# A change to a kernel

A Trainium2 kernel in raw Bass. Each change is traced through the code before it is run; then its result is given, and at the end why.

## The inputs

From the reference program:

~~~python
D_MODEL = 1024
BATCH = 1
SEQ = 256
DEPTH = 1
CHUNK = 64
RET_HEADS = 4
RET_HEAD_DIM = D_MODEL // 8
RET_WIDTH = RET_HEADS * RET_HEAD_DIM
POOL_WINDOWS = (2, 4, 8, 16)
POOL_GROUPS = len(POOL_WINDOWS)
POOL_GROUP_DIM = D_MODEL // 8
POOL_WIDTH = POOL_GROUPS * POOL_GROUP_DIM
MIX_WIDTH = RET_WIDTH + POOL_WIDTH
IN_WIDTH = 4 * RET_WIDTH + POOL_WIDTH
D_FF = ((8 * D_MODEL // 3 + 127) // 128) * 128
CONV_WIDTH = 3
ROPE_BASE = 10000.0
LN_EPS = 1e-5
RMS_EPS = 1e-6
DEEPNORM_ALPHA = (2.0 * DEPTH) ** 0.25
DEEPNORM_BETA = (8.0 * DEPTH) ** -0.25
Q_BLOCK = 128
HG_HEADS = 8
HG_DK = 128
HG_DV = D_MODEL // HG_HEADS
HG_KW = HG_HEADS * HG_DK
HG_VW = HG_HEADS * HG_DV
FOX_HEADS = 8
FOX_DH = 128
FOX_W = FOX_HEADS * FOX_DH
MEM_LEN = 256
MEM_HEADS = 4
MEM_DH = D_MODEL // MEM_HEADS
D_FF_2 = 2816
N_BRANCH = 2
EPS = 1e-6
IN_SPLITS = [HG_KW, HG_KW, HG_VW, HG_VW, FOX_W, FOX_W, FOX_W, FOX_HEADS, N_BRANCH * D_MODEL]
IN_COLS = sum(IN_SPLITS)
def setup_inputs(seed=0):
    out = dict(first_inputs(seed))
    for name, value in second_inputs(seed + 1).items():
        if name != "x":
            out[name + "_2"] = value
    return out
def setup_inputs(seed=0):
    import zlib
    import numpy as np
    out = dict(_drawn_inputs(seed))
    spreads = {}
    factors = {'conv_b': 8.0, 'b_gate_2': 8.0, 'ffn2_pre_g_2': 3.106, 'ffn2_post_g_2': 4.236}
    for name, (base, spread) in spreads.items():
        noise = np.random.default_rng([zlib.crc32(name.encode()), seed]).standard_normal(out[name].shape)
        drawn = base * np.exp(spread * noise) if base else spread * noise
        out[name] = __import__('jax').numpy.asarray(drawn.astype(out[name].dtype))
    for name, factor in factors.items():
        out[name] = (out[name] * factor).astype(out[name].dtype)
    return out
~~~

## The kernel

This version passes the check below. Parts that the changes do not touch are left out, as marked.

~~~python
from contextlib import ExitStack
import numpy as np
import concourse.bass as bass
from concourse import mybir
ALU = mybir.AluOpType
ACT = mybir.ActivationFunctionType
F32 = mybir.dt.float32
F32R = mybir.dt.float32r
BF16 = mybir.dt.bfloat16
U8 = mybir.dt.uint8
AX_X = mybir.AxisListType.X
P = 128
S = 256
TT = S // P
D = 1024
KC = D // P
NB = 512
# ... lines 18 to 21 left out
CHUNK = 64
WIDTHS = (2, 4, 8, 16)
HH = 8
HALF = HH // 2
MH = 4
ALPHA = 2.0 ** 0.25
# ... lines 28 to 35 stand in the diff
for _lv in LEVELS:
    MASK_AT[_lv] = MASKS
    MASKS += TT * HALF * (P // (2 * _lv))
ORDER = np.concatenate([np.arange(P)[::-1], np.arange(P, S)])
# ... lines 40 to 50 left out
BLOCKS = (("win1", 5), ("wout1", 2), ("up1", FB), ("down1", 0), ("upA", FB), ("downA", 0),
# ... lines 52 to 59 left out
HG_STEPS = tuple((hf, lv) for hf in range(2) for lv in (0, *LEVELS, 128))
HG_SLOT = {u: [] for u in range(36)}
for _n, _step in enumerate(HG_STEPS):
    _hf, _k = divmod(_n, len(HG_STEPS) // 2)
# ... lines 64 to 87 left out
def aux_plan():
    order, out, used = [], {}, [0] * 8
    def use(key, bank=None):
        n = len(order)
        bank = 4 + n % 4 if bank is None else bank
        order.append(key)
        out[key] = (n, bank, used[bank])
        used[bank] += 1
# ... lines 96 to 103 stand in the diff
    for g in range(2):
        use(("poolT", g))
    for h in range(RH):
        use(("rscore", h))
    for g in range(2):
        use(("pooly", g))
    for tt in range(TT):
        use(("rout", tt))
    splits("mixr", 2)
    splits("x1")
    for j in range(TOKEN_UP1):
        use(("convg", j), 6)
        use(("convv", j), 7)
    splits("f1")
    for j in range(FB):
        use(("hA", j), 4 + j % 2)
    splits("m2")
    for u in range(36):
        j, last = u // 2, u % 2 == 1
        if u == 3:
            use(("flogz", 0))
        if u == 4:
            use(("flog", 0))
        if u == 7:
            use(("flog", 1))
        if u >= 2 and last and WIN2[j - 1][0] in ("f", "q", "fq", "fk"):
            for g in range(2):
                use((WIN2[j - 1][0] + "T", 2 * ((j - 1) % 2) + g))
        for n in HG_SLOT[u]:
            hf, lv = HG_STEPS[n]
            for g in range(1 if lv else 2):
                use(("lv", hf, lv, g))
            if lv == 128:
                for tt in range(TT):
                    use(("hgo", hf, tt))
        if u in OA_SLOT:
            use(("oa", OA_SLOT[u]))
        for n in FOX_SLOT[u]:
            if n < HH:
                use(("fs", n))
            if 1 <= n < HH + 1:
                use(("fp", n - 1))
            if n >= 2:
                use(("fo", n - 2))
# ... lines 148 to 150 left out
    for key in MEM_ORDER:
        use(key)
    splits("f2")
    for j in range(FB):
        use(("hB", j), 4 + j % 2)
# ... lines 156 to 159 left out
PAIR = pair_plan()
AUX = aux_plan()
NS = {name: TT * n for n, name in enumerate(NORMS)}
NS["mix_half"] = NS["ret0"]
def build(nc, dram, out_dram):
    ctx = ExitStack()
    with ctx:
        nc_sem = {}
        def sem(name):
            if name not in nc_sem:
                nc_sem[name] = ctx.enter_context(nc.semaphore(name))
            return nc_sem[name]
# ... lines 172 to 174 left out
        def place(name, shape, dt, at):
            size = int(np.prod(shape[1:])) * {F32: 4, F32R: 4, BF16: 2, U8: 1}[dt]
            marks[name] = (at, at + size)
            assert base <= at and at + size <= top, (name, at, size, top)
            return nc.alloc_sbuf_tensor_at(name, shape, dt, offset=at)
        KB = 1024
        raw = place("raw", [P, SLOTS, 4 * NB], F32, base)
        rest = place("rest", [P, SLOTS, 4 * NB], F32R, base)
        high = place("high", [P, SLOTS, 4 * NB], F32R, base + 48 * KB)
        x = place("x", [P, TT, D], F32, base + 96 * KB)
        y = place("y", [P, TT, D], F32, base + 104 * KB)
        xt_high = place("xt_high", [P, KC, S], F32R, base + 112 * KB)
        xt_rest = place("xt_rest", [P, KC, S], F32R, base + 120 * KB)
# ... lines 188 to 205 left out
        area = -(-at // 256) * 256
        for name, shape, after in (("convw", [P, FC * 3], 0), ("convb", [P, FC], 288), ("pscale", [P, 4], 384),
                                   ("lbl", [P, 2, HH], 416), ("flb", [P, HH], 480), ("lb", [P, 4, HH], 512)):
            small[name] = place(name, shape, F32, area + 60 * KB + after)
        small["wgain"] = place("wgain", [P, 2, KC], F32, area + 64 * KB)
# ... lines 211 to 213 left out
        ht_rest = place("ht_rest", [P, FC, S], F32R, area + 22 * KB)
        gv = place("gv", [P, 2, TT, NB], F32, area + 44 * KB)
        conv = place("conv", [P, 2, 2, S], F32, area + 52 * KB)
# ... lines 217 to 222 stand in the diff
        rg = place("rg", [P, TT, NB], F32, area + 12 * KB)
        rp = place("rp", [P, TT, NB], F32, area + 16 * KB)
        ra = place("ra", [P, TT, NB], F32, area + 20 * KB)
# ... lines 226 to 269 left out
        wf_raw = place("wf_raw", [P, KC, HH], F32, area + 62 * KB)
        wf_parts = place("wf_parts", [P, KC, 2 * HH], F32R, area + 62 * KB + 256)
# ... lines 272 to 280 left out
        at_high = place("at_high", [P, KC, S], F32R, area + 38 * KB)
        at_rest = place("at_rest", [P, KC, S], F32R, area + 16 * KB)
# ... lines 283 to 285 left out
        mt_high = place("mt_high", [P, KC, S], F32R, area + 38 * KB)
        mt_rest = place("mt_rest", [P, KC, S], F32R, area + 16 * KB)
        mk_high = place("mk_high", [P, KC, S], F32R, area + 46 * KB)
        mk_rest = place("mk_rest", [P, KC, S], F32R, area)
        mq_high = place("mq_high", [P, KC, S], F32R, area + 54 * KB)
        mq_rest = place("mq_rest", [P, KC, S], F32R, area + 24 * KB)
# ... lines 292 to 303 left out
        unit_high, unit_rest, unit_used = sem("unit_high"), sem("unit_rest"), sem("unit_used")
        pair_taken = [sem(f"pair_taken{n}") for n in range(2)]
        aux_done = sem("aux_done")
        aux_taken = [None] * 4 + [sem(f"aux_taken{n}") for n in range(4, 8)]
# ... lines 308 to 314 stand in the diff
        roots_ready = sem("roots_ready")
        tile_done = sem("tile_done")
        x_ready = sem("x_ready")
# ... lines 318 to 323 left out
        root_count = {key: n + 1 for n, key in enumerate(ROOT_ORDER)}
        x_count = {name: 2 * TT * (n + 1) for n, name in
                   enumerate(("ln1", "ln2", "ffn1_post", "mix_post", "mem_post", "ffn2_post"))}
        normed_count = {name: 2 * TT * (n + 1) for n, name in
                        enumerate(("mix_pre", "mem_pre"))}
        def x_at(name, tt, q=1):
            return x_count[name] - 2 * TT + 2 * tt + q + 1
        def normed_at(name, tt, q=1):
# ... lines 332 to 354 left out
        def gain_of(u):
            for n, name in enumerate(("upA", "upB")):
# ... lines 357 to 362 left out
        def product_at(name, tt, n):
            before = sum(k for other, k in TILE_SIGNALS[:[o for o, _ in TILE_SIGNALS].index(name)])
            if name == "wout2":
                return (tile_done, before + 1) if tt == 0 else (unit_used, filled(name, 1))
            if tt == 0:
                return tile_done, before + n + 1
            if n == 1:
                return unit_used, filled(name, 1)
            return (tile_done, before + 3) if name.startswith("down") else (unit_used, filled(name, 1) - 1)
# ... lines 372 to 389 stand in the diff
                    sync.wait_ge(unit_used, u - SLOTS + 1)
                for dst, src in parts(raw[:, slot, :]):
                    sync.dma_start(dst, src).then_inc(unit_landed[slot], 16)
# ... lines 393 to 408 left out
            for name, k in BLOCKS:
                w = dram[{"win1": "w_in", "wout1": "w_out", "up1": "w_up", "down1": "w_down",
# ... lines 411 to 415 left out
                if name in HALVES:
                    for n, (j, half) in enumerate(HALF_ORDER[name]):
# ... lines 418 to 427 left out
                for j in range(k):
                    c0 = ({"win1": WIN1, "win2": WIN2}[name][j][1] if name.startswith("win") else
                          j * NB + {"mva": D, "mvb": D + NB}.get(name, 0))
                    if u + 2 * j == 0:
# ... lines 432 to 437 stand in the diff
                    if (tt, q) == (1, 1):
                        sync.wait_ge(sem("quarter_ready"), 2)
                    else:
# ... lines 441 to 444 left out
        def _(pool):
            pool.wait_ge(unit_landed[3], 32)
            for t, src in ((ropec, "c_ropec"), (ropes, "c_ropes")):
                pool.dma_start(t[:], dram[src]).then_inc(rope_landed, 16)
            for t, src in ((window, "c_window"), (decay, "c_decay"), (small["pscale"], "pool_scale")):
                pool.dma_start(t[:], dram[src]).then_inc(consts1_landed, 16)
            pool.dma_start(wpool[:, :, :], dram["w_pool"].rearrange("g c d -> c g d")).then_inc(consts1_landed, 16)
# ... lines 452 to 454 left out
            def rotate(j, dst):
                pool.wait_ge(pair_taken[j], taken("win1", j)[1])
# ... lines 457 to 459 left out
                for tt in range(TT):
                    c4 = ropec[:, tt, :].unsqueeze(1).to_broadcast([P, RH, P])
                    pool.tensor_tensor(d4[:, tt], s4[:, tt], c4, ALU.mult).then_inc(rotated, 1)
                    for half in range(2):
                        o = slice(half * 64, half * 64 + 64)
                        i = slice(64 - half * 64, 128 - half * 64)
# ... lines 466 to 470 left out
            for name, src in (("wgain", "ffn_pre"), ("convw", "conv_w"), ("convb", "conv_b"), ("causal", "c_causal")):
                pool.dma_start(small[name][:], dram[src]).then_inc(consts1_landed, 16)
            rotate(1, rk)
            pool.dma_start(small["lbl"][:, :, :], dram["hg_lb_logits_2"]).then_inc(consts2_landed, 16)
            pool.dma_start(small["flb"][:, :], dram["fox_f_bias_2"].partition_broadcast(P)).then_inc(consts2_landed, 16)
            pool.dma_start(wf_raw[:, :, :], dram["w_in_2"].rearrange("(k p) n -> p k n", p=P)
                           [:, :, FLOGIT:FLOGIT + HH]).then_inc(consts2_landed, 16)
            pool.dma_start(identb[:, :], dram["c_identb"]).then_inc(consts2_landed, 16)
            def clear_scores(hf):
                pool.memset(ha[:, :, :, :], 0.0).then_inc(sem("scores_clear"), 1)
            def cross_diff(hf):
                cr, b = small["crossref"][:, HALF * hf:HALF * hf + HALF], hb[:, hf, 1, :, :]
                e = he_cross[hf]
                last = lambda ap: ap.unsqueeze(2).to_broadcast([P, HALF, CHUNK])
                pool.tensor_tensor(cr, b[:, :, CHUNK], b[:, :, 0], ALU.add).then_inc(sem("cross_sum"), 1)
                pool.tensor_tensor(e[:, 1, :, 0:CHUNK], b[:, :, 0:CHUNK], last(b[:, :, 0]), ALU.subtract)
                pool.tensor_tensor(e[:, 0, :, CHUNK:P], hb[:, hf, 0, :, CHUNK:P], last(hb[:, hf, 0, :, CHUNK - 1]), ALU.add)
                pool.wait_ge(sem("cross_sum"), hf + 1)
                pool.tensor_tensor(e[:, 1, :, CHUNK:P], b[:, :, CHUNK:P], last(cr), ALU.subtract).then_inc(sem("cross_diff"), 1)
            def diff(n):
# ... lines 491 to 493 left out
                if lv == 64:
                    ref = grid(b, lv - 1, (HALF * P + 1, TT), (2 * lv, blocks), (0, lv))
                    ins = pool.tensor_tensor(key_tokens(e, HALF * P, lv), key_tokens(b, HALF * P, lv), ref, ALU.subtract)
                else:
                    every = lambda ap: grid(ap, 0, (HALF * P, TT), (2 * lv, blocks), (1, 2 * lv))
                    ref = grid(b, lv - 1, (HALF * P + 1, TT), (2 * lv, blocks), (0, 2 * lv))
                    ins = pool.tensor_tensor(every(e), every(b), ref, ALU.subtract)
                ins.then_inc(sem("level_diff"), 1)
            def differences(hf):
                first = HG_STEPS.index((hf, LEVELS[0]))
                for n in range(first, first + len(LEVELS)):
# ... lines 505 to 521 left out
            for n, name in enumerate(GAINS):
# ... lines 523 to 528 left out
                if name == "hg_norm":
                    pool.dma_start(levels32[:, :], dram["c_levels"]).then_inc(levels_landed, 16)
                    pool.dma_start(scanstart[:, :], dram["c_starts"]).then_inc(levels_landed, 16)
# ... lines 532 to 538 left out
        def _(pe):
            done = [0]
            def unit(u, products, between=None):
                slot = u % SLOTS
                pe.wait_ge(unit_rest, u + 1)
                for n, (sh, sr, c, out, first, last) in enumerate(products):
                    if between and n == len(products) // 2:
                        between()
                    wh, wr = high[:, slot, c:c + NB], rest[:, slot, c:c + NB]
# ... lines 548 to 550 left out
                mm.then_inc(unit_used, 1)
            def chunk_products(name, j, half, tt, th=xt_high, tr=xt_rest):
                n, _ = PAIR[name, j]
                if name == "wout1" and half == 0:
                    return [(pool_high[:, k, tt * P:(tt + 1) * P], pool_rest[:, k, tt * P:(tt + 1) * P], k * NB,
                             pair_of[n][:, tt, :], k == 0, False) for k in range(4)]
                at = HALVES.get(name, (0, 1))[half]
                return [(th[:, 4 * at + k, tt * P:(tt + 1) * P], tr[:, 4 * at + k, tt * P:(tt + 1) * P], k * NB,
                         pair_of[n][:, tt, :], half == 0 and k == 0, half == 1 and k == 3) for k in range(4)]
# ... lines 560 to 563 left out
            def half_block(name, j, half, th=xt_high, tr=xt_rest, between=None):
                if half == 0:
                    wait_pair(name, j)
                tiles = [chunk_products(name, j, half, tt, th, tr) for tt in range(TT)]
                unit(UNIT[name] + 2 * j + half, [tiles[tt][k] for k in range(4) for tt in range(TT)], between)
            def by_tiles(u, passes, before=None):
                for tt in range(TT):
                    for k, (n, products, signal) in enumerate(passes(tt)):
                        slot = (u + n) % SLOTS
                        if tt == 0:
                            pe.wait_ge(unit_rest, u + n + 1)
                        if before:
                            before(tt, k)
                        for sh, sr, c, out, first, last in products:
                            wh, wr = high[:, slot, c:c + NB], rest[:, slot, c:c + NB]
# ... lines 579 to 587 left out
            def first_units(name, key, src, ready):
# ... lines 589 to 598 left out
                by_tiles(UNIT[name], lambda tt: [(n, chunk_products(name, n // 2, n % 2, tt), unit_used if tt else None)
                                                 for n in range(LEAD)], before)
            def alternate(name, j, n, between=None):
                wait_pair(name, j)
                tiles = [chunk_products(name, j, 0, tt) for tt in range(TT)]
                unit(UNIT[name] + n, [tiles[tt][k] for k in range(4) for tt in range(TT)], between)
            def last_block(name, j):
                wait_pair(name, j)
                by_tiles(UNIT[name] + 2 * j, lambda tt: [(half, chunk_products(name, j, half, tt),
                                                          unit_used if tt else tile_done if half else None) for half in range(2)])
            def full_block(name, j, th=xt_high, tr=xt_rest):
# ... lines 610 to 614 left out
            def down(name, i, then=None):
                if i == 0:
                    pe.wait_ge(unit_rest, UNIT[name] + 1)
                    for n in (1, 0):
# ... lines 619 to 621 left out
                        for kc in range(2):
                            for tt in range(TT):
                                sh, sr, c, out, first, last = down_products(kc, tt, n)
                                wh, wr = high[:, UNIT[name] % SLOTS, c:c + NB], rest[:, UNIT[name] % SLOTS, c:c + NB]
                                pe.matmul(out, sh, wh, start=first, stop=False)
                                pe.matmul(out, sh, wr, start=False, stop=False)
                                mm = pe.matmul(out, sr, wh, start=False, stop=last)
                    mm.then_inc(unit_used, 1)
                elif i < FB - LEAD:
                    unit(UNIT[name] + i, [down_products(kc, tt, n) for kc in (2 * i, 2 * i + 1) for tt in range(TT) for n in range(2)])
                elif i == FB - 1:
                    start = FB - LEAD
                    def passes(tt):
                        for n in range(2):
                            for k in range(LEAD):
                                last = k == LEAD - 1
                                signal = unit_used if tt and n else tile_done if last else None
# ... lines 639 to 650 left out
            def wait_taken(*keys):
                for key in keys:
                    _, bank, used = AUX[key]
                    pe.wait_ge(aux_taken[bank], used + 1)
            def transposes(key, sources, then=None):
                out = aux(key)
                for n, src in enumerate(sources):
                    mm = pe.transpose(out[:, n * P:(n + 1) * P], src, ident[:, :])
                mm.then_inc(aux_done, 1)
            def token_groups(name, src, wait, kq=2):
                for g in range(TT * kq):
                    tt, q = divmod(g, kq)
                    wait(tt, q)
                    transposes((name, g), [src(tt, 4 * q + c) for c in range(4)])
            def from_x(tt, c):
                return x[:, tt, c * P:(c + 1) * P]
# ... lines 667 to 669 left out
                transposes((name, g), [src[:, tt, c * P:(c + 1) * P]
                                       for c in (2 * (g % 2), 2 * (g % 2) + 1) for tt in range(TT)])
            def warm(n):
# ... lines 673 to 716 stand in the diff
                    head_pairs("rT" + what, src, g)
            rotated_transposes(0, "q", rq)
            half_block("win1", 3, 0)
            rotated_transposes(1, "k", rk)
            pe.wait_ge(pair_taken[0], taken("win1", 2)[1])
# ... lines 722 to 731 left out
            half_block("win1", 3, 1)
# ... lines 733 to 738 left out
            half_block("win1", 4, 0)
# ... lines 740 to 747 left out
            pe.wait_ge(pair_taken[1], taken("win1", 3)[1])
# ... lines 749 to 759 left out
            half_block("win1", 4, 1)
# ... lines 761 to 768 left out
            def before(tt, k):
                if k == 1:
                    wait_taken(("mixr", tt))
                if tt == 1 and k == 2:
                    tile_transposes("x1", from_x, x1_ready, 0, (0,))
            by_tiles(UNIT["wout1"] + 1, lambda tt: [(k, chunk_products("wout1", (0, 0, 1)[k], int(k > 0), tt),
                                                     unit_used if tt else tile_done if k else None) for k in range(3)], before)
# ... lines 776 to 788 left out
            def feature_half(j, half):
# ... lines 790 to 799 left out
                pe.wait_ge(unit_rest, u + 1)
                for k in range(4):
                    th, tr = xt_high[:, 4 * half + k, :], xt_rest[:, 4 * half + k, :]
                    for g in range(2):
                        for c in range(2):
                            at = k * NB + g * 256 + c * P
                            wh, wr = high[:, slot, at:at + P], rest[:, slot, at:at + P]
# ... lines 807 to 810 left out
                mm.then_inc(unit_used, 1)
# ... lines 812 to 917 left out
            for u in range(36):
# ... lines 919 to 936 left out
                if u >= 2 and half == 1 and WIN2[j - 1][0] in ("f", "q", "fq", "fk"):
                    n, count = taken("win2", j - 1)
                    pe.wait_ge(pair_taken[n], count)
                    tiles = (1, 0) if WIN2[j - 1][0] in ("f", "q") else (0, 1)
# ... lines 941 to 953 left out
                for n in FOX_SLOT[u]:
                    if n == 0:
                        wait_taken(*((w + "T", g) for w in ("fq", "fk") for g in range(4)))
# ... lines 957 to 969 left out
            def feature_half(name, j, half, th, tr, between=None):
# ... lines 971 to 974 left out
                pe.wait_ge(unit_rest, u + 1)
                for k in range(4):
# ... lines 977 to 979 left out
                    for c in range(4):
                        at = k * NB + c * P
                        wh, wr = high[:, slot, at:at + P], rest[:, slot, at:at + P]
# ... lines 983 to 986 left out
                mm.then_inc(unit_used, 1)
# ... lines 988 to 1064 left out
        def _(act):
# ... lines 1066 to 1073 left out
            def split_to(n):
                while split[0] < min(n, UNIT["end"]):
                    u = split[0]
                    act.wait_ge(unit_landed[u % SLOTS], 32 * (u // SLOTS + (u % SLOTS > 1)))
                    if u >= SLOTS:
                        act.wait_ge(unit_used, u - SLOTS + 1)
                    c = slice(0, 4 * NB)
                    g = gain_of(u)
                    if g is None:
                        act.activation(high[:, u % SLOTS, c], raw[:, u % SLOTS, c], ACT.Copy).then_inc(unit_high, 1)
# ... lines 1084 to 1091 left out
            def aux(key):
                n, bank, _ = AUX[key]
                act.wait_ge(aux_done, n + 1)
                return ps[:, bank, :]
            def group_to_high(key, dst):
                src = aux(key)
                if len(dst.shape) == 3:
                    src = src.rearrange("p (k n) -> p k n", k=dst.shape[1])
                act.activation(dst, src, ACT.Copy).then_inc(group_high, 1)
            def tile_groups(name, tt, dst=xt_high):
                for q in range(2):
                    group_to_high((name, 2 * tt + q), dst[:, 4 * q:4 * q + 4, tt * P:(tt + 1) * P])
            def token_groups(name, dst=xt_high):
                for tt in range(TT):
                    tile_groups(name, tt, dst)
            def take(key, dst, **how):
                _, bank, _ = AUX[key]
# ... lines 1109 to 1113 left out
                act.activation(dst, src, ACT.Copy, **how).then_inc(aux_taken[bank], 1)
            def block_values(name, j):
                act.wait_ge(unit_used, filled(name, j))
                return pair_of[taken(name, j)[0]]
            def take_block(name, j, dst, func=ACT.Copy, **how):
                n, _ = taken(name, j)
# ... lines 1120 to 1164 left out
                step(act.activation(y[:, tt, NB:D], pair_of[1][:, tt, :], ACT.Square, scale=D ** -0.5,
                                    accum_out=sums[:, c:c + 1]))
                settle()
                roots_of(sums[:, c:c + 1], "mix_post", tt, 1, partsum[:, 1, tt:tt + 1])
# ... lines 1169 to 1174 stand in the diff
            def lead_high(k):
                u, n = divmod(k, 4)
# ... lines 1177 to 1196 stand in the diff
                split_to(UNIT["win1"] + 2 * j + 4)
                take_block("win1", j, dst)
            for g in range(2):
                take(("rTq", g), rqT[:, 2 * g:2 * g + 2, :])
            split_to(UNIT["win1"] + 9)
# ... lines 1202 to 1205 left out
            split_to(UNIT["win1"] + 10)
            take_block("win1", 3, rv[:, :, :])
            split_to(UNIT["wout1"] + 3)
            for g in range(2):
                out = aux(("pooly", g))
                for c in range(2):
                    ins = act.activation(pooly[:, 2 * g + c, :], out[:, c * S:(c + 1) * S], ACT.Copy,
# ... lines 1213 to 1218 left out
                act.activation(pool_high[:, 2 * g:2 * g + 2, :], pooly[:, 2 * g:2 * g + 2, :], ACT.Copy)\
# ... lines 1220 to 1224 left out
            take_block("win1", 4, rg[:, :, :], ACT.Silu)
            split_to(UNIT["up1"] + 1)
            for tt in range(TT):
                group_to_high(("mixr", tt), xt_high[:, 0:4, tt * P:(tt + 1) * P])
# ... lines 1229 to 1231 left out
            tile_groups("x1", 0)
            layer_root("ln1", 1)
            tile_groups("x1", 1)
            def conv_values(j):
                if j < TOKEN_UP1:
                    out = aux(("convg", j))
                else:
                    act.wait_ge(unit_used, filled("up1", j))
# ... lines 1240 to 1252 left out
                act.activation(ht_high[:, 2 * j:2 * j + 2, :], conv[:, j % 2, :, :], ACT.Copy)\
# ... lines 1254 to 1268 left out
            tile_groups("f1", 0)
# ... lines 1270 to 1296 left out
            act.activation(wf_high, wf_raw[:, :, :], ACT.Copy).then_inc(sem("wf_high"), 1)
# ... lines 1298 to 1341 left out
            for u in range(36):
# ... lines 1343 to 1349 left out
                if u == 3:
                    src = aux(("flogz", 0))[0:2 * HH, 0:S]
                    act.activation(flogz[:, :], src, ACT.Copy).then_inc(aux_taken[AUX["flogz", 0][1]], 1)
                if u == 4:
                    fox_log_sigmoids()
                if u == 8:
                    act.wait_ge(sem("fcum_ready"), 1)
                    for c0, w in ((0, P), (P, S)):
                        act.activation(fbias[0:FROWS, c0:c0 + w], fcum[:, 0:w], ACT.Copy).then_inc(sem("fcum_high"), 1)
# ... lines 1359 to 1410 left out
                for n in FOX_SLOT[u]:
                    if 1 <= n < HH + 1:
                        take(("fp", n - 1), fpT[:, (n - 1) % 2, :])
                    if n < HH:
                        act.wait_ge(sem("fox_max"), TT * (n + 1))
                        _, bank, _ = AUX["fs", n]
# ... lines 1417 to 1424 left out
            act.wait_ge(unit_used, UNIT["brA"])
            for g in range(4):
# ... lines 1427 to 1429 left out
                act.activation(xt_high[:, k, :], fo[:, k, :], ACT.Copy).then_inc(sem("fo_high"), 1)
# ... lines 1431 to 1462 left out
            def value_high(name, c):
                act.activation(mv_high[:, :, c:c + NB], block_values(name, 0), ACT.Copy).then_inc(sem("value_high"), 1)
# ... lines 1465 to 1469 left out
            def exponentials(h):
                act.wait_ge(sem("mem_max"), h + 1)
                _, bank, _ = AUX["ms", h]
# ... lines 1473 to 1522 left out
        def _(vec):
# ... lines 1524 to 1531 left out
            def split_to(n):
                while split[0] < min(n, UNIT["end"]):
# ... lines 1534 to 1538 left out
                    if g is None:
                        vec.tensor_tensor(rest[:, slot, c], raw[:, slot, c], high[:, slot, c].bitcast(F32),
                                          ALU.subtract).then_inc(unit_rest, 1)
                    else:
# ... lines 1543 to 1548 left out
                        ins.then_inc(unit_rest, 1)
                    split[0] += 1
            def aux(key):
                n, bank, _ = AUX[key]
# ... lines 1553 to 1556 left out
            def group_to_rest(key, dst_high, dst_rest):
                _, bank, _ = AUX[key]
# ... lines 1559 to 1561 left out
                vec.tensor_tensor(dst_rest, src, dst_high.bitcast(F32), ALU.subtract).then_inc(aux_taken[bank], 1)
            def tile_groups(name, tt, th=xt_high, tr=xt_rest, halves_=(0, 1)):
                for q in halves_:
                    at = (slice(None), slice(4 * q, 4 * q + 4), slice(tt * P, (tt + 1) * P))
                    group_to_rest((name, 2 * tt + q), th[at], tr[at])
# ... lines 1567 to 1569 left out
            def block_values(name, j):
                vec.wait_ge(unit_used, filled(name, j))
# ... lines 1572 to 1601 left out
            def post_norm(name, scale, tt, following=None):
                half_scaled(name, scale, tt, 1)
                r = recip_roots(name, tt)
                for n, c in enumerate(halves_of):
                    if tt == 1:
                        vec.wait_ge(pair_taken[n], PAIR[PRODUCT_OF[name], n][1] + 1)
                    if (name, tt, n) == ("ffn2_post", 1, 1):
                        for c in (slice(NB, D - NB // 2), slice(D - NB // 2, D)):
# ... lines 1610 to 1616 left out
            def mix_post_norm(tt):
                r, g = recip_roots("mix_post", tt), gain("mix_post")
                for n, c in enumerate(halves_of):
# ... lines 1620 to 1633 left out
            def fox_scale(h):
                _, bank, used = AUX["fs", h]
# ... lines 1636 to 1642 left out
            def half_stats(product, tt, n):
                c = slice(n * NB, (n + 1) * NB)
# ... lines 1645 to 1656 left out
            def layer_norm(name, tt):
                r, g, b = recip_roots(name, tt), gain(name + "_g"), gain(name + "_b")
                for q, c in enumerate(halves_of):
                    step(vec.scalar_tensor_tensor(y[:, tt, c], y[:, tt, c], meanvar[:, tt, 0:1], g[:, c], ALU.subtract, ALU.mult))
# ... lines 1661 to 1664 left out
            vec.memset(eps[:, 1:2], RMS_EPS).then_inc(eps_ready, 1)
            def lead_rest(k):
                u, n = divmod(k, 4)
                c = slice(n * NB, (n + 1) * NB)
# ... lines 1669 to 1685 stand in the diff
            vec.wait_ge(consts1_landed, 16 * CONSTS1)
            for h in range(RH):
                src = aux(("rscore", h))
                took(("rscore", h), vec.tensor_tensor(rsc[:, h, :], src[:, 0:384], decay[:, h, :], ALU.mult))
            split_to(UNIT["wout1"] + 3)
            for g in range(2):
                vec.wait_ge(sem("pool_high"), g + 1)
                k = slice(2 * g, 2 * g + 2)
                vec.tensor_tensor(pool_rest[:, k, :], pooly[:, k, :], pool_high[:, k, :].bitcast(F32), ALU.subtract)\
# ... lines 1695 to 1700 left out
            for tt in range(TT):
# ... lines 1702 to 1706 left out
                vec.wait_ge(pair_taken[0], taken("win1", 4)[1])
                vec.tensor_tensor(o, o, rg[:, tt, :], ALU.mult).then_inc(sem("ret_ready"), 1)
            split_to(UNIT["wout1"] + 4)
            for tt in range(TT):
# ... lines 1711 to 1716 stand in the diff
            layer_norm("ln1", 0)
            tile_groups("x1", 0, halves_=(0,))
            half_stats("wout1", 1, 0)
            tile_groups("x1", 0, halves_=(1,))
            half_stats("wout1", 1, 1)
            layer_norm("ln1", 1)
            tile_groups("x1", 1)
            def conv_values(j):
# ... lines 1725 to 1727 left out
                for tap, back in ((1, 1), (0, 2)):
                    for c in range(2):
                        w = small["convw"][:, 3 * (2 * j + c) + tap:3 * (2 * j + c) + tap + 1]
                        d, g = conv[:, j % 2, c, :], src[:, c, :]
                        for m in range(back):
                            first = d[:, P + m:P + m + 1]
                            step(vec.scalar_tensor_tensor(first, g[:, back - 1 - m:back - m], w, first, ALU.mult, ALU.add))
# ... lines 1735 to 1754 left out
                k = slice(2 * j, 2 * j + 2)
                vec.tensor_tensor(ht_rest[:, k, :], conv[:, j % 2, :, :], ht_high[:, k, :].bitcast(F32),
                                  ALU.subtract).then_inc(sem("ffn_rest"), 1)
# ... lines 1758 to 1770 left out
            tile_groups("f1", 0, halves_=(0,))
            half_stats("down1", 1, 0)
            tile_groups("f1", 0, halves_=(1,))
            half_stats("down1", 1, 1)
            layer_norm("ln2", 1)
            tile_groups("f1", 1)
            def ffn(u_name, d_name, h_name, pre, following):
                def hidden_rest(j):
                    k = slice(2 * j, 2 * j + 2)
# ... lines 1780 to 1815 left out
            vec.tensor_tensor(lbl[:, :, :], lbl[:, :, :], lb[:, 2, :].unsqueeze(1).to_broadcast([P, 2, HH]),
                              ALU.subtract).then_inc(sem("lb_shifted"), 1)
# ... lines 1818 to 1909 left out
            for u in range(36):
# ... lines 1911 to 1959 left out
                if half and j and WIN2[j - 1][0] == "f":
# ... lines 1961 to 1981 left out
                    last = HALF * P - 1
# ... lines 1983 to 2133 left out
            def normalise(h):
                _, bank, used = AUX["ms", h]
# ... lines 2136 to 2171 left out
            tile_groups("f2", 0, halves_=(0,))
            half_scaled("mem_post", 1.0, 1, 0)
            tile_groups("f2", 0, halves_=(1,))
            post_norm("mem_post", 1.0, 1)
            tile_groups("f2", 1)
# ... lines 2177 to 2181 left out
def constants():
# ... lines 2183 to 2186 left out
    causal = np.where(at[None, :, :] <= at.T[:, :, None], 0.0, NEG).astype(f32)
# ... lines 2188 to 2222 left out
def kernel(**inputs):
    import concourse.bacc as _bacc
    from concourse.bass_utils import run_bass_kernel_spmd as _run
# ... lines 2226 to 2231 stand in the diff
    bias = np.asarray(inputs["b_gate_2"])[0]
    laid["gain_gate0"], laid["gain_gate1"] = bias[:D], bias[D:]
    laid["fox_f_bias_2"] = np.asarray(inputs["fox_f_bias_2"])[0]
    laid["ffn_pre"] = np.stack([np.asarray(inputs[k])[0].reshape(KC, P).T for k in ("ffn1_pre_g_2", "ffn2_pre_g_2")], 1)
    laid["conv_w"] = np.asarray(inputs["conv_w"])[0].reshape(3, FC, P).transpose(2, 1, 0).reshape(P, FC * 3)
    laid["conv_b"] = np.asarray(inputs["conv_b"])[0].reshape(FC, P).T
    laid["pool_scale"] = np.asarray(inputs["pool_scale"])[0].reshape(RH, P).T
    laid["hg_lb_logits_2"] = np.asarray(inputs["hg_lb_logits_2"]).transpose(2, 0, 1)
    laid.update(constants())
    arrays, dram = {}, {}
    for name, a in laid.items():
        a = np.ascontiguousarray(a)
        arrays[f"in_{name}_dram"] = a
        dram[name] = nc.dram_tensor(f"in_{name}_dram", a.shape, mybir.dt.from_np(a.dtype), kind="ExternalInput").ap()
    out = nc.dram_tensor("out_0_dram", (S, D), F32, kind="ExternalOutput").ap()
    build(nc, dram, out)
    r = _run(nc, [arrays], core_ids=[0])
    return r.results[0]["out_0_dram"].reshape(1, S, D)[:, ORDER]
~~~

## The check

Each version is built for the chip and then run in the instruction-level simulator with its race detector on. The run must end, and the outputs must be finite and agree with the reference within bounds. A version can fail by a data race, a semaphore race, a deadlock, NaN or inf, wrong values, a read of memory that it has not written, or a refusal by the build. The simulator fills memory that was never written with NaN and refuses most reads of bytes that still belong to an earlier tile.

## Change 1, to the kernel above

~~~diff
--- before.py
+++ after.py
@@ -28,8 +28,9 @@
 LN_EPS, RMS_EPS = 1e-5, 1e-6
 SLOTS = 6
 LEAD = 3
-WARM = (6, 4)
+WARM = 7
 GSLOTS = 3
+XT_PARTS = ((0, 1), (1, 2), (2, 4), (4, 6), (6, 8))
 LEVELS = (1, 2, 4, 8, 16, 32, 64)
 MASK_AT = {0: 0}
 MASKS = P
@@ -96,8 +97,6 @@
     def splits(name, n=4):
         for g in range(n):
             use((name, g))
-    for g in (0, 2, 1, 3):
-        use(("x", g))
     for what in "qk":
         for g in range(2):
             use(("rT" + what, g))
@@ -217,6 +216,7 @@
         convs = place("convs", [P, 2, S], F32, area + 56 * KB)
         act_ = place("act", [P, 2, TT, 256], F32, area + 44 * KB)
         hid = place("hid", [P, 2, TT, 256], F32, area + 48 * KB)
+        xt_raw = place("xt_raw", [P, KC, S], F32, area)
         rq = place("rq", [P, TT, NB], F32, area)
         rk = place("rk", [P, TT, NB], F32, area + 4 * KB)
         rv = place("rv", [P, TT, NB], F32, area + 8 * KB)
@@ -308,7 +308,9 @@
         group_high = sem("group_high")
         gain_landed = [sem(f"gain_landed{n}") for n in range(GSLOTS)]
         consts1_landed, consts2_landed = sem("consts1_landed"), sem("consts2_landed")
-        ident_landed, x_landed = sem("ident_landed"), [sem(f"x_landed{g}") for g in range(4)]
+        ident_landed, x_landed = sem("ident_landed"), sem("x_landed")
+        xt_landed = [sem(f"xt_landed{n}") for n in range(len(XT_PARTS))]
+        xt_split = sem("xt_split")
         lead_landed = [sem(f"lead_landed{k}") for k in range(8)]
         mem_landed, out_stored, levels_landed = sem("mem_landed"), sem("out_stored"), sem("levels_landed")
         eps_ready = sem("eps_ready")
@@ -372,18 +374,17 @@
         block = ctx.enter_context(nc.Block())
         @block.sync
         def _(sync):
-            def load_x(tt, q):
-                c = slice(q * NB, (q + 1) * NB)
-                sync.dma_start(x[:, tt, c], dram["x"][tt * P:(tt + 1) * P, c]).then_inc(x_landed[2 * tt + q], 16)
-            load_x(0, 0)
+            def load_xt(n):
+                k0, k1 = XT_PARTS[n]
+                sync.dma_start(xt_raw[:, k0:k1, :], dram["x_t"].rearrange("(k p) t -> p k t", p=P)[:, k0:k1, :])\
+                    .then_inc(xt_landed[n], 16)
             def load_lead(w, c0):
                 for k in range(8):
                     unit, n = divmod(k, 4)
                     sync.dma_start(raw[:, unit, n * NB:(n + 1) * NB], w[k * P:(k + 1) * P, c0:c0 + NB]).then_inc(lead_landed[k], 16)
-                    if k == 3:
-                        load_x(1, 0)
-                        load_x(0, 1)
-                        load_x(1, 1)
+                    for part, (k0, _) in enumerate(XT_PARTS):
+                        if part and k0 == k + 1:
+                            load_xt(part)
             def load(u, parts):
                 slot = u % SLOTS
                 if u >= SLOTS:
@@ -432,6 +433,8 @@
                         load_lead(w, c0)
                     else:
                         load_block((u + 2 * j, u + 2 * j + 1), w, c0)
+                if name == "win1":
+                    sync.dma_start(x[:, :, :], dram["x"].rearrange("(t p) c -> p t c", p=P)).then_inc(x_landed, 16)
             for tt in range(TT):
                 for q in range(2):
                     c = slice(q * NB, (q + 1) * NB) if (tt, q) != (1, 1) else slice(D - NB // 2, D)
@@ -673,44 +676,30 @@
                 for _ in range(n):
                     pe.matmul(ps[:, 7, :], warmth[:, 0:P], warmth[:, :], start=True, stop=True)
             pe.wait_ge(sem("warm_ready"), 1)
-            warm(WARM[0])
-            pe.wait_ge(ident_landed, 16)
-            def input_transposes(g):
-                pe.wait_ge(x_landed[g], 16)
-                transposes(("x", g), [from_x(g // 2, 4 * (g % 2) + c) for c in range(4)])
-            input_transposes(0)
-            warm(WARM[1])
-            wait_taken(("x", 0))
-            for tt in range(TT):
-                for k, (sh, sr, c, out, first, last) in enumerate(chunk_products("win1", 0, 0, tt)):
-                    if tt == 0:
-                        pe.wait_ge(*((sem("lead_rest"), k + 1) if k < 3 else (unit_rest, 1)))
-                    if (tt, k) == (0, 2):
-                        input_transposes(2)
-                    if (tt, k) == (0, 3):
-                        input_transposes(1)
-                    if (tt, k) == (1, 0):
-                        wait_taken(("x", 2))
-                    if (tt, k) == (1, 1):
-                        input_transposes(3)
-                    wh, wr = high[:, 0, c:c + NB], rest[:, 0, c:c + NB]
-                    pe.matmul(out, sh, wh, start=first, stop=False)
+            warm(WARM)
+            for k in range(KC):
+                unit_, n = divmod(k, 4)
+                if k == 0:
+                    pe.wait_ge(xt_split, 1)
+                    pe.wait_ge(sem("lead_high"), 1)
+                for tt in range(TT):
+                    sh, _, c, out, first, _ = chunk_products("win1", 0, unit_, tt)[n]
+                    if k == 0:
+                        pe.matmul(out, sh, high[:, unit_, c:c + NB], start=first, stop=False)
+                pe.wait_ge(*((sem("lead_rest"), 3 * unit_ + n + 1) if n < 3 else (unit_rest, unit_ + 1)))
+                pe.wait_ge(xt_split, 2 * [p for p, (k0, k1) in enumerate(XT_PARTS) if k0 <= k < k1][0] + 2)
+                for tt in range(TT):
+                    sh, sr, c, out, first, last = chunk_products("win1", 0, unit_, tt)[n]
+                    wh, wr = high[:, unit_, c:c + NB], rest[:, unit_, c:c + NB]
+                    if k:
+                        pe.matmul(out, sh, wh, start=first, stop=False)
                     pe.matmul(out, sh, wr, start=False, stop=False)
                     mm = pe.matmul(out, sr, wh, start=False, stop=last)
-            mm.then_inc(unit_used, 1)
-            wait_taken(("x", 1), ("x", 3))
-            tiles = [chunk_products("win1", 0, 1, tt) for tt in range(TT)]
-            for k in range(4):
-                pe.wait_ge(*((sem("lead_rest"), k + 4) if k < 3 else (unit_rest, 2)))
-                for tt in range(TT):
-                    sh, sr, c, out, first, last = tiles[tt][k]
-                    wh, wr = high[:, 1, c:c + NB], rest[:, 1, c:c + NB]
-                    pe.matmul(out, sh, wh, start=first, stop=False)
-                    pe.matmul(out, sh, wr, start=False, stop=False)
-                    mm = pe.matmul(out, sr, wh, start=False, stop=last)
-            mm.then_inc(unit_used, 1)
+                if n == 3:
+                    mm.then_inc(unit_used, 1)
             full_block("win1", 1)
             full_block("win1", 2)
+            pe.wait_ge(ident_landed, 16)
             def rotated_transposes(n, what, src):
                 pe.wait_ge(sem("rope_done"), n + 1)
                 for g in range(2):
@@ -1169,6 +1158,7 @@
             def layer_root(name, tt):
                 act.wait_ge(sem("var_ready"), x_at(name, tt) // 2)
                 roots_of(meanvar[:, tt, 1:2], name, tt, 1, eps[:, 0:1])
+            act.dma_start(xt_raw[:, 0, :], dram["x_t"][0:P, :]).then_inc(xt_landed[0], 16)
             act.dma_start(small["ident"][:, :], dram["c_ident"]).then_inc(ident_landed, 16)
             act.wait_ge(eps_ready, 2)
             step(act.activation(partsum[:, 0, :], eps[:, 0:2], ACT.Copy))
@@ -1177,20 +1167,21 @@
                 c = slice(n * NB, (n + 1) * NB)
                 act.wait_ge(lead_landed[k], 16)
                 act.activation(high[:, u, c], raw[:, u, c], ACT.Copy).then_inc(sem("lead_high") if n < 3 else unit_high, 1)
-            def input_high(g):
-                tt, q = divmod(g, 2)
-                group_to_high(("x", g), xt_high[:, 4 * q:4 * q + 4, tt * P:(tt + 1) * P])
+            def input_high(n):
+                k0, k1 = XT_PARTS[n]
+                act.wait_ge(xt_landed[n], 16)
+                act.activation(xt_high[:, k0:k1, :], xt_raw[:, k0:k1, :], ACT.Copy).then_inc(xt_split, 1)
             lead_high(0)
-            input_high(0)
             lead_high(1)
+            input_high(1)
             lead_high(2)
+            input_high(2)
             lead_high(3)
-            input_high(2)
             lead_high(4)
-            input_high(1)
+            input_high(3)
             lead_high(5)
-            input_high(3)
             lead_high(6)
+            input_high(4)
             lead_high(7)
             split[0] = 2
             for j, dst in enumerate((stage[:, 0, :, :], stage[:, 1, :, :], rp[:, :, :])):
@@ -1669,17 +1660,25 @@
                 vec.wait_ge(*((sem("lead_high"), 3 * u + n + 1) if n < 3 else (unit_high, u + 1)))
                 vec.tensor_tensor(rest[:, u, c], raw[:, u, c], high[:, u, c].bitcast(F32), ALU.subtract)\
                     .then_inc(sem("lead_rest") if n < 3 else unit_rest, 1)
+            def input_rest(n):
+                k0, k1 = XT_PARTS[n]
+                vec.wait_ge(xt_split, 2 * n + 1)
+                vec.tensor_tensor(xt_rest[:, k0:k1, :], xt_raw[:, k0:k1, :], xt_high[:, k0:k1, :].bitcast(F32), ALU.subtract)\
+                    .then_inc(xt_split, 1)
+            vec.wait_ge(xt_landed[0], 16)
+            vec.tensor_copy(xt_high[:, 0, :], xt_raw[:, 0, :]).then_inc(xt_split, 1)
+            input_rest(0)
             lead_rest(0)
-            tile_groups("x", 0, halves_=(0,))
             lead_rest(1)
+            input_rest(1)
             lead_rest(2)
+            input_rest(2)
             lead_rest(3)
-            tile_groups("x", 1, halves_=(0,))
             lead_rest(4)
-            tile_groups("x", 0, halves_=(1,))
+            input_rest(3)
             lead_rest(5)
-            tile_groups("x", 1, halves_=(1,))
             lead_rest(6)
+            input_rest(4)
             lead_rest(7)
             split[0] = 2
             split_to(UNIT["win1"] + 10)
@@ -1711,6 +1710,7 @@
                 at = (slice(None), slice(0, 4), slice(tt * P, (tt + 1) * P))
                 group_to_rest(("mixr", tt), xt_high[at], xt_rest[at])
             split_to(UNIT["up1"] + 2)
+            vec.wait_ge(x_landed, 16)
             half_stats("wout1", 0, 0)
             split_to(UNIT["up1"] + LEAD)
             half_stats("wout1", 0, 1)
@@ -2226,6 +2226,7 @@
     nc = _bacc.Bacc("TRN2", target_bir_lowering=False, num_devices=1)
     laid = {name: np.asarray(inputs[name])[0] for name in _WEIGHTS}
     laid["x"] = np.asarray(inputs["x"])[0][ORDER]
+    laid["x_t"] = laid["x"].T
     laid["mem_2"] = np.asarray(inputs["mem_2"])[0]
     for name, src in _VECTORS.items():
         laid["gain_" + name] = np.asarray(inputs[src])[0]
~~~

### Trace

1. The diff, hunk by hunk.
   - Constants: `WARM = 7` and `XT_PARTS` with five parts over k 0..7.
   - `aux_plan`: four `("x", g)` uses removed.
   - `xt_raw`: new [P,8,256] F32 buffer at `area`.
   - Semaphores: `x_landed` becomes a single one; `xt_landed[0..4]` and `xt_split` are new.
   - Sync: x loads replaced by `load_xt(1..4)` among the lead loads, and one x load after win1.
   - PE: input transposes removed, win1 block 0 loop rewritten, `ident_landed` wait moved down.
   - ACT: DMA of `xt_raw[:, 0, :]`; `input_high(1..4)` writes `xt_high`.
   - Vector: copy of part 0, `input_rest(0..4)`, and an `x_landed` wait before `half_stats`.
   - Host: `x_t` is the transpose of x.

2. Aux plan. Removing four keys shifts n by 4, so `4 + n % 4` gives the same banks; `used` counts and `aux_done` positions are recomputed from the same plan. Both the ACT and Vector consumers of ("x", g) are gone, as are the PE producers, so the aux counts stay matched. The bodies that count `group_high` on Vector are left out. The four ACT and four Vector calls go together.

3. Space and overlap. `xt_raw` takes 8·256·4 = 8192 bytes at `area`, covering `rq` (0..4 KB) and `rk` (4..8 KB). Is `rq` written while `xt_raw` is still read? Pool's `rotate` runs after `pair_taken[j]`, which `take_block` raises after the block's `unit_used`. PE raises that after waiting `xt_split` for 10 at k = 6 and 7. Total increments are 1 (copy) + 4 (ACT) + 5 (Vector) = 10, so the value 10 needs all of them. That overlap closes on the total.

4. DMA parts. `load_lead` issues part 1 after k=0, part 2 after k=1, part 3 after k=3 and part 4 after k=5; ACT's queue issues part 0. Each part has its own semaphore raised by 16, and each reader waits for 16. The slice [P, k1-k0, 256] matches the rearranged `x_t` slice. `laid["x_t"]` exists before the dram tensors are made and is made contiguous by `ascontiguousarray`. These close.

5. PE loop, flags and weights. For k=0 `unit_`=0, n=0, `first` is true and the two `high` products start each tile's accumulation; the rest products follow without `start`. For k=3 the wait is `unit_rest` 1, and `unit_used` rises. For k=4 the wait is `lead_rest` 4, matching three increments from unit 0. For k=7, `unit_rest` 2, with `last` true on the final product. The two tiles go to `pair_of[n][:, tt, :]`, as in the old loop. Arithmetic and counts on weights are right.

6. Removed waits. The old PE waited on `wait_taken(("x", g))`, which tied `xt_high`/`xt_rest` to PE. The new tie is `xt_split` alone, with thresholds 2p+2 for part p, plus `xt_split` 1 before k=0's `high` products. Everything depends on the meaning of those values.

7. Who raises `xt_split`? Vector: `vec.tensor_copy(xt_high[:, 0, :], ...).then_inc(xt_split, 1)`, then `input_rest(n)`, each +1. ACT: `input_high(n)`, each +1. The intended sequence is copy=1, rest0=2, high1=3, rest1=4, high2=5, rest2=6, up to rest4=10. Does ACT wait for Vector's previous increment? `input_high(n)` contains only `act.wait_ge(xt_landed[n], 16)`. `lead_high(k)` waits only `lead_landed[k]`. The sole earlier wait on Vector is `eps_ready`, raised by memsets ahead of the copy. So high1 is unordered against copy and rest0.

8. First trip with a different order. Part 0 comes by ACT's own DMA, part 1 by sync's queue after the first lead load. The Trainium skill's DMA page says that completion is not ordered across DMAs on the 16 engines. If lead 0, lead 1 and part 1 land before part 0, ACT's high1 makes `xt_split` 1 while Vector still waits on `xt_landed[0]`. PE then passes `pe.wait_ge(xt_split, 1)` and, with `lead_high` at 1, reads `xt_high[:, 0, :]` unwritten. Could another line stop it? The only other wait there is `lead_high`, raised by ACT itself. None does.

9. Value 2, even with part 0 first: copy makes 1, high1 can make 2 before `input_rest(0)` finishes. PE's `wait_ge(xt_split, 2)` at k=0 stands beside `lead_rest` 1. Vector issues `lead_rest(0)` after `input_rest(0)`, so `lead_rest` 1 does suggest rest0 came earlier in that queue, and strict FIFO on Vector helps here. The semaphore wait itself is still met by either increment.

10. A middle trip. Vector's `input_rest(1)` waits 3. Copy=1, rest0=2, then high1 gives 3; as high2 follows high1 on ACT, Vector's own wait for 3 is sound once copy and rest0 precede it on its queue. PE's wait for part 1, value 4: after copy, rest0, high1, the fourth can be high2, because `input_high(2)` does not wait for `input_rest(1)`. PE at k=1 then also waits `lead_rest` 2, but Vector issues `lead_rest(1)` before `input_rest(1)`, so that does not cover it. PE can read `xt_rest[:, 1, :]` before it is written. Part 2: value 6 can likewise be copy, rest0, high1, rest1, high2, high3; at k=2 the `lead_rest` 3 precedes `input_rest(2)`. So the wait can be met by different increments here too.

11. Remaining places. `x` is loaded on sync after win1; Vector waits `x_landed` 16 before `half_stats`, its first printed reader there. `ident` is awaited before `rotated_transposes`. `ident_landed` is raised by the one ACT DMA. Operands are legal: SBUF copies and subtracts with F32R written by ACT and Vector. No cyclic wait appears.

12. Weighing. The counts total correctly, so a hang is not expected. The fault is that `xt_split` is raised by two engines with no ordering of ACT's increments after Vector's, and thresholds 1, 2, 4, 6 and 8 assume one interleaving. The lack of ordering holds on every schedule; stale reads through it occur only on some. A detector that follows increments should name the semaphore first, ahead of the data race on `xt_rest` or `xt_high` that follows from it. The forecast is a semaphore race on `xt_split`.

Verdict before the run: it fails with a semaphore race (chance of passing: 6 in 100).

### Result

The version failed with a semaphore race.

~~~text
SemaphoreRace: Activation (I-7042) increments semaphore 129:xt_split from 2 to 3 and is not ordered after DVE (I-8440)'s wait for it >= 1, which can be met by DVE (I-8438) (incremented it to 1) and also by this update: on hardware the wait may pass after either.
~~~

## Trying a fix

Step 7 found it: I-7042, likely ACT's `input_high(1)`, raises `xt_split` from 2 to 3, unordered against `input_rest(0)`'s wait for 1 (I-8440), met by the copy I-8438. Each engine needs its own count; one added semaphore also cures the PE waits.

~~~diff
--- before.py
+++ after.py
@@ -311,5 +311,5 @@
         ident_landed, x_landed = sem("ident_landed"), sem("x_landed")
         xt_landed = [sem(f"xt_landed{n}") for n in range(len(XT_PARTS))]
-        xt_split = sem("xt_split")
+        xt_split, xt_lifted = sem("xt_split"), sem("xt_lifted")
         lead_landed = [sem(f"lead_landed{k}") for k in range(8)]
         mem_landed, out_stored, levels_landed = sem("mem_landed"), sem("out_stored"), sem("levels_landed")
@@ -688,5 +688,5 @@
                         pe.matmul(out, sh, high[:, unit_, c:c + NB], start=first, stop=False)
                 pe.wait_ge(*((sem("lead_rest"), 3 * unit_ + n + 1) if n < 3 else (unit_rest, unit_ + 1)))
-                pe.wait_ge(xt_split, 2 * [p for p, (k0, k1) in enumerate(XT_PARTS) if k0 <= k < k1][0] + 2)
+                pe.wait_ge(xt_split, [p for p, (k0, k1) in enumerate(XT_PARTS) if k0 <= k < k1][0] + 2)
                 for tt in range(TT):
                     sh, sr, c, out, first, last = chunk_products("win1", 0, unit_, tt)[n]
@@ -1171,5 +1171,5 @@
                 k0, k1 = XT_PARTS[n]
                 act.wait_ge(xt_landed[n], 16)
-                act.activation(xt_high[:, k0:k1, :], xt_raw[:, k0:k1, :], ACT.Copy).then_inc(xt_split, 1)
+                act.activation(xt_high[:, k0:k1, :], xt_raw[:, k0:k1, :], ACT.Copy).then_inc(xt_lifted, 1)
             lead_high(0)
             lead_high(1)
@@ -1663,5 +1663,5 @@
             def input_rest(n):
                 k0, k1 = XT_PARTS[n]
-                vec.wait_ge(xt_split, 2 * n + 1)
+                vec.wait_ge(*((xt_lifted, n) if n else (xt_split, 1)))
                 vec.tensor_tensor(xt_rest[:, k0:k1, :], xt_raw[:, k0:k1, :], xt_high[:, k0:k1, :].bitcast(F32), ALU.subtract)\
                     .then_inc(xt_split, 1)
~~~

Only Vector now raises `xt_split`: the copy makes 1 and `input_rest(n)` makes n + 2, the value PE awaits for part n. ACT alone raises `xt_lifted` to n, which `input_rest(n)` awaits, so PE's wait also covers the high part. The total on `xt_split` is 6, and PE asks for at most 6. One semaphore is added. The remaining risk is a hidden overlap of `xt_raw` with a left-out buffer, which seems small. Chance of passing: 86 in 100.

The patched version passed the check.

The run confirms that one count per engine passes the check; the patched version was not run on a chip. The try's "Each engine needs its own count" is stricter than the rule: waits that put the increments of the two engines in order would also do. The patch cures the fault: `xt_split` now belongs to DVE alone and `xt_lifted` to Activation alone. It adds no wait, gives up no overlap and keeps all of the change. The four hunks ran together, so none is proven alone. That I-7042 is `input_high(1)` stays likely, and no further place needs mending.

## Why change 1 failed

Where every increment is 1, as here, a wait for a count proves which write has landed only if each increment it did not count is ordered after the wait, or after the increments that it counted. Activation's increment is ordered neither after the wait for 1 nor after the copy's increment, which that wait counted. Before the change `wait_taken(("x", g))` kept it: Activation raised `group_high` and DVE raised `aux_taken`.

A chip would be exposed: PE could read `xt_high` or `xt_rest` before the write. `input_rest(0)` could also pass its wait on Activation's increment while the copy is still in flight; the Trainium skill's VectorE page reports stale same-engine reads when no semaphore intervenes.

The trace in hindsight. One sentence is loose: step 4 says that each reader waits for 16, but `input_rest(n)` reads `xt_raw` too and waits only on `xt_split`. Its conclusion stands, since DVE supplies at most n + 1 of the 2n + 1 awaited, so `input_high(n)`, which waited for `xt_landed[n]`, must be in; part 0 is awaited earlier on DVE's queue. Step 7 decided the case, and it holds.

The recounts of step 3 (10 increments) and step 10 (`lead_rest` 2 at k=1, issued before `input_rest(1)`) hold.

The gap is that steps 8 to 10 followed the PE waits and `input_rest(1)`'s wait for 3, not `input_rest(0)`'s wait for 1, which the message names. Step 10's "sound" holds for the data: DVE supplies at most 2 of that 3, so `input_high(1)` must be in. It does not hold for the count: `input_high(2)` is ordered neither after that wait nor after the copy and `input_rest(0)`, which the wait counts.

Step 3 relied on `take_block`, partly left out. Neither the failing run nor the patched version's pass tests the early-read schedules of steps 8 and 10.

To carry over. When a change lets two engines increment one semaphore, check for each wait, the producer's own included, whether an increment from the other engine can meet it; if that increment is one the wait does not count, and it is ordered neither after the wait nor after the increments that the wait counts, the count alone does not tell which of the writes has landed.
